# A change to a kernel

A Trainium2 kernel in raw Bass. Each change is traced through the code before it is run; then its result is given, and at the end why.

## The inputs

From the reference program:

~~~python
D_MODEL = 1024
BATCH = 1
SEQ = 512
DEPTH = 2
N_A = DEPTH // 2
N_B = DEPTH - N_A
POOL_WINDOWS = (2, 4, 8, 16)
POOL_GROUP = D_MODEL // len(POOL_WINDOWS)
N_HEADS = 16
HEAD_DIM = 64
N_KV_GROUPS = 4
HEADS_PER_GROUP = N_HEADS // N_KV_GROUPS
CMP_STRIDE = 16
CMP_LEN = 2 * CMP_STRIDE
CMP_HIDDEN = 128
SLC_BLOCK = 64
N_SELECT = 16
WINDOW = 512
Q_BLOCK = 64
N_BRANCH = 3
ROPE_THETA = 500000.0
ROT_DIM = HEAD_DIM // 4
D_FF = 2816
CONV_W = 3
PLE_DIM = 256
EPS = 1e-6
NEG = -1e30
FORCE_SCORE = 1e4
N_Q_HEADS = 8
N_KV_HEADS = 2
GROUP = N_Q_HEADS // N_KV_HEADS
WINDOW_2 = 128
ATTN_BLOCK = WINDOW_2
Q_WIDTH = N_Q_HEADS * HEAD_DIM
KV_WIDTH = N_KV_HEADS * HEAD_DIM
NUM_BUCKETS = 32
MAX_DISTANCE = 128
CONV_CHANNELS = D_MODEL // 2
CONV_WIDTH = 31
EVEN_IN = Q_WIDTH + 2 * KV_WIDTH + 2 * CONV_CHANNELS
EVEN_CAT = Q_WIDTH + CONV_CHANNELS
LRU_WIDTH = D_MODEL
LRU_HEADS = 8
LRU_BLOCK = LRU_WIDTH // LRU_HEADS
LRU_CONV_WIDTH = 4
RG_LRU_C = 8.0
RMS_EPS = 1e-6
LN_EPS = 1e-5
def setup_inputs(seed=0):
    out = dict(first_inputs(seed))
    for name, value in second_inputs(seed + 1).items():
        if name != "x":
            out[name + "_2"] = value
    return out
def setup_inputs(seed=0):
    import zlib
    import numpy as np
    out = dict(_drawn_inputs(seed))
    spreads = {}
    factors = {'norm_kv': 4.431,
     'cmp_pos_k': 8.0,
     'ffn_conv_b': 2.669,
     'norm_ple': 5.079,
     'norm_ffn1_2': 4.685,
     'norm_mix_2': 3.375,
     'norm_ffn2_2': 5.568,
     'attn_sinks_2': 27.675,
     'conv_ln_g_2': 22.066,
     'conv_ln_b_2': 22.727,
     'gate_a_b_2': 47.764,
     'gate_x_b_2': 31.503,
     'norm_final_2': 22.041,
     'conv_b_b_2': 8.0,
     'lru_conv_b_2': 4.387,
     'rel_bias_2': 3.17}
    for name, (base, spread) in spreads.items():
        noise = np.random.default_rng([zlib.crc32(name.encode()), seed]).standard_normal(out[name].shape)
        drawn = base * np.exp(spread * noise) if base else spread * noise
        out[name] = jnp.asarray(drawn.astype(out[name].dtype))
    for name, factor in factors.items():
        out[name] = (out[name] * factor).astype(out[name].dtype)
    return out
~~~

## The kernel

This version passes the check below. Parts that the changes do not touch are left out, as marked.

~~~python
from contextlib import ExitStack
import concourse.bass as bass
import numpy as np
from concourse import mybir
F32 = mybir.dt.float32
F32R = mybir.dt.float32r
BF16 = mybir.dt.bfloat16
I32 = mybir.dt.int32
ALU = mybir.AluOpType
ACT = mybir.ActivationFunctionType
AX = mybir.AxisListType.X
P = 128
T = 512
NT = T // P
D = 1024
ND = D // P
DFF = 2816
NF = DFF // P
HALF_F = NF // 2
SLOT = 16
# ... lines 21 to 23 left out
HD = 64
QK_SCALE = HD ** -0.5
# ... lines 26 to 28 left out
CS = 16
NCMP = T // CS - 1
NC = 32
TAPS = 31
PAD = 3
CC = 4
# ... lines 35 to 49 left out
VC, _at = {}, 0
for _name, _n in VEC_LIST:
    VC[_name] = _at
    _at += _n
NVEC = _at
# ... lines 55 to 64 left out
J0, TILES, SEGS_BEFORE = {}, [], [0]
for _name, _jobs, _tiles, _segs in STAGES:
    J0[_name] = len(TILES)
# ... lines 68 to 76 left out
PREP_OF = {n: i for i, n in enumerate(PREPS)}
H_COUNT = {}
_at = 0
for _name in PREPS:
    H_COUNT[_name] = _at
    if _name in GAIN:
        _at += ND
ACC_READS = {"pool": 0, "up": 44, "down": 0, "ple": 16, "kproj": 8, "vproj": 4, "gates": 2, "qproj": 8, "wout": 0,
             "ein": 12, "einv": 5, "rec": 8, "lgate": 0, "ogate": 8}
FREE0, _at = {}, 4
for _name, _, _, _ in STAGES:
    FREE0[_name] = _at
    _at += ACC_READS[_name.rstrip("0123456789")]
STAGE_ORDER = []
# ... lines 91 to 97 left out
NEXT_PREP = {"pool": "up0", "down0": "ple0", "ple0": "kv", "wout0": "up1", "down1": "ple1", "ple1": "final1",
             "final1": "up2", "down2": "mixe", "wout1": "up3", "down3": "up4", "down4": "mixo", "wout2": "up5",
             "down5": "final2"}
BAND = P + CS
# ... lines 102 to 115 stand in the diff
    return sum(NT - kb for kb in USES[x]) * P
def use_at(x, kb):
    return sum(NT - k for k in USES[x] if k < kb) * P
# ... lines 119 to 121 left out
def x_before(prep):
    return ND * PREP_OF[prep]
# ... lines 124 to 133 left out
def build(nc, a, stop_after=None):
    with ExitStack() as ctx:
        def sb(name, shape, dt=F32, to=ctx):
            return to.enter_context(nc.sbuf_tensor(name, shape, dt))
        def sem(name):
            return ctx.enter_context(nc.semaphore(name))
        x = sb("x", [P, ND, T])
        with ExitStack() as part:
# ... lines 142 to 147 stand in the diff
        w_hi = [sb(f"w_hi{s}", [P, SLOT * P], F32R) for s in range(2)]
        w_lo = [sb(f"w_lo{s}", [P, SLOT * P], F32R) for s in range(2)]
        vec = sb("vec", [P, NVEC])
        rs = sb("rs", [P, T])
        sq_sum = sb("sq_sum", [P, T])
# ... lines 153 to 155 left out
        sq = sb("sq", [P, T])
        silu_g = sb("silu_g", [P, T])
        hid = sb("hid", [P, 2, T])
        ones = sb("ones", [P, P])
        ident = sb("ident", [P, P])
        eps = sb("eps", [P, 2])
# ... lines 162 to 176 left out
        with ExitStack() as part:
# ... lines 178 to 207 left out
            with ExitStack() as sub:
                rcos = sb("rcos", [P, T], to=sub)
                rsin = sb("rsin", [P, T], to=sub)
# ... lines 211 to 231 stand in the diff
            rc = sb("rc", [P, ND, T], to=part)
            ra = sb("ra", [P, ND, T], to=part)
# ... lines 234 to 238 left out
        bank = [ctx.enter_context(nc.psum_tensor(f"bank{i}", [P, T], F32)) for i in range(8)]
        STAT, CONV_A, CONV_G, MISC, LN = 4, 5, 6, 7, 7
# ... lines 241 to 245 left out
        w_hi_done, w_lo_done = sem("w_hi_done"), sem("w_lo_done")
        const_set = sem("const_set")
        ident_set = sem("ident_set")
        seg_done = sem("seg_done")
        acc_free = sem("acc_free")
        x_ready = sem("x_ready")
        h_hi_done, h_lo_done = sem("h_hi_done"), sem("h_lo_done")
# ... lines 253 to 268 left out
        rs_turned, rs_col_done = sem("rs_turned"), sem("rs_col_done")
# ... lines 270 to 281 left out
        qk_done, max_done, nmax_done, exp_done = sem("qk_done"), sem("max_done"), sem("nmax_done"), sem("exp_done")
        fac_done, scaled, scaled_a, turned = sem("fac_done"), sem("scaled"), sem("scaled_a"), sem("turned")
        kept_v, kept_a, pv_done = sem("kept_v"), sem("kept_a"), sem("pv_done")
# ... lines 285 to 291 stand in the diff
        lam_vec, lam_act, lgate_done, g_sig, lru_act, lru_vec, lru_pool = (
# ... lines 293 to 298 stand in the diff
        enabled = STAGE_ORDER if stop_after is None else STAGE_ORDER[:STAGE_ORDER.index(stop_after) + 1]
        n_jobs = max([J0[s] + JOBS_OF[s] for s in enabled if s in J0])
# ... lines 301 to 304 left out
        def _(sp):
# ... lines 306 to 309 left out
            sp.dma_start(vec[:], a["vec"]).then_inc(vec_loaded, 16)
            def load(stage, q, u):
                j = J0[stage] + u
                n = TILES[j] * P
                if j >= 1:
                    sp.wait_ge(w_lo_done, J0[stage] + q - 1)
# ... lines 316 to 373 left out
        def _(pe):
            def three(out, wh, wl, mh, ml, first, final):
                pe.matmul(out, wh, mh, start=first, stop=False)
                pe.matmul(out, wh, ml, start=False, stop=False)
                return pe.matmul(out, wl, mh, start=False, stop=final)
            def tile_of(slot, n):
                return w_hi[slot][:, n * P:(n + 1) * P], w_lo[slot][:, n * P:(n + 1) * P]
# ... lines 381 to 439 left out
            def dense(stage, q, hi, lo, ready, base, residual=None, after=None, chunks=ND, banks=4):
                j = J0[stage] + q
                pe.wait_ge(w_lo_done, j + 1)
                for g in range(2):
                    n = 2 * q + g
                    if residual is None:
                        pe.wait_ge(acc_free, FREE0[stage] + n + 1 - banks)
                    elif n >= 4:
                        pe.wait_ge(x_ready, x_before(residual) + n - 3)
                    for k in range(ND):
                        if n == 0 and k < chunks:
                            pe.wait_ge(ready, base + k + 1)
                        mm = three(bank[n % banks][:], *tile_of(j % 2, g * ND + k), hi[:, k], lo[:, k], k == 0, k == ND - 1)
                    mm.then_inc(seg_done, 1)
                    if after is not None:
                        after(n)
# ... lines 456 to 598 left out
                def qk(u, i):
                    s, b, g = unit(u)
                    t = T_ORDER[i]
                    n, cols = (t + 1) * P, slice(t * P, (t + 1) * P)
                    if u == 0 and i == 0:
                        pe.wait_ge(k_done, 8)
                        pe.wait_ge(k_hi_done, 16)
                        pe.wait_ge(k_lo_done, 8)
                        pe.wait_ge(cs_vec, NT)
                        pe.wait_ge(acc_free, FREE0["qproj"] + 8)
                    if b == 0 and i == 0:
                        pe.wait_ge(q_lo_done, s + 1)
                    if u >= 1:
                        pe.wait_ge(u_exp, 4 * (u - 1) + i + 1)
                    out = bank[t][:, 0:n]
                    pe.matmul(out, oq[:, s, cols], kst[:, b, g, 0, 0:n], start=True, stop=False)
                    pe.matmul(out, oq[:, s, cols], kst[:, b, g, 1, 0:n], start=False, stop=False)
                    pe.matmul(bank[t][:, cols], mask_bf[:, 0], mask_bf[:, 1], start=False, stop=True).then_inc(u_qk, 1)
                def turn(u, x):
                    n = 3 * u + x
                    if x == 0:
                        pe.wait_ge(u_scaled, NT * (u + 1))
                    if n >= 2:
                        pe.wait_ge(u_lo, n - 1)
                    else:
                        pe.wait_ge(cs_lo, n + 3)
                    for kb in USES[x]:
                        for t in range(kb, NT):
                            at, to = t * (t + 1) // 2 * P + kb * P, use_at(x, kb) + (t - kb) * P
                            mm = pe.transpose(bank[4 + n % 2][:, to:to + P], probs[u % 3][:, at:at + P], ident[:])
                    mm.then_inc(u_turned, 1)
                def pv(u, x):
                    s, b, g = unit(u)
                    n, out = 3 * u + x, bank[6 + s % 2]
                    if b == 0 and x == 0 and s >= 2:
                        pe.wait_ge(o_sum, s - 1)
                    if n == 0:
                        pe.wait_ge(acc_free, FREE0["vproj"] + NT)
                    pe.wait_ge(u_lo, n + 1)
                    for kb in USES[x]:
                        at = n % SLOTS * T + use_at(x, kb)
                        wide = slice(at, at + (NT - kb) * P)
                        pe.matmul(out[:, kb * P:T], vst[:, kb, b, g], p_hi_ring[:, wide], start=b == 0 and kb == 0, stop=False)
                        mm = pe.matmul(out[:, kb * P:T], vst[:, kb, b, g], p_lo_ring[:, wide], start=False, stop=False)
                    mm.then_inc(u_pv, 1)
# ... lines 644 to 676 left out
            def even():
# ... lines 678 to 683 left out
                pe.wait_ge(w_lo_done, j + 1)
                pe.wait_ge(acc_free, FREE0["einv"] - 3)
                for k in range(ND):
                    mm = three(bank[0][:], *tile_of(j % 2, k), h_hi[:, k], h_lo[:, k], k == 0, k == ND - 1)
                mm.then_inc(seg_done, 1)
                for t in range(NT):
                    pe.wait_ge(acc_free, FREE0["einv"] + t - 2)
                    cols = slice(t * P, (t + 1) * P)
# ... lines 692 to 695 left out
                    mm.then_inc(seg_done, 1)
                pe.wait_ge(diag_vec, 1)
                turn_rs(PREP_OF["mixe"] + 1)
                pe.wait_ge(diag_in, 16)
                for i in range(4):
                    if i >= 2:
# ... lines 702 to 753 stand in the diff
                          after=lambda n: stats("mixo") if n == 0 else None)
                def lru_gates(c):
                    j = J0["lgate"]
# ... lines 757 to 767 left out
                pe.wait_ge(w_lo_done, J0["lgate"] + 1)
# ... lines 769 to 771 left out
            for stage in enabled:
# ... lines 773 to 788 left out
                elif stage == "rec":
                    odd()
                elif stage == "final2":
                    stats("final2")
                elif stage == "wout0":
# ... lines 794 to 802 stand in the diff
                        dense(stage, q, r_hi, r_lo, y_lo, 0, residual="up5")
        @block.scalar
        def _(act):
            def split_w(j, count=None, segs=None):
                if j >= n_jobs:
                    return
                act.wait_ge(w_loaded[j % 2], 16 * (j // 2 + 1) if count is None else count)
                if j >= 2:
                    act.wait_ge(seg_done, SEGS_BEFORE[j - 1] if segs is None else segs)
                n = TILES[j] * P
                act.activation(w_hi[j % 2][:, 0:n], w_raw[j % 2][:, 0:n], ACT.Copy).then_inc(w_hi_done, 1)
            def wait_apart(s, count):
                act.wait_ge(s, count)
                if not isinstance(count, int):
                    act.wait_ge(const_set, 3)
            def root(prep):
                n = PREP_OF[prep]
                act.wait_ge(stat_done, n + 1)
                act.activation(rs[:], bank[STAT][:], ACT.Sqrt, bias=eps[:, 0:1], scale=1.0 / D).then_inc(root_done, 1)
# ... lines 822 to 1014 left out
            def attention():
# ... lines 1016 to 1042 left out
                for u in range(UNITS + 6):
# ... lines 1044 to 1061 left out
                    if u == 1:
# ... lines 1063 to 1068 left out
                        for r in range(4):
                            rows = slice(32 * r, 32 * (r + 1))
                            src = vcm[rows, r % 2::2].unsqueeze(2).broadcast_to([32, 2, 2, HD])
                            to = vcw[rows, r::4, 0:HD].rearrange("p (i j) d -> p i j d", i=2)
                            act.activation(to, src, ACT.Copy).then_inc(vc_hi_done, 1)
            def residual(stage):
# ... lines 1075 to 1079 left out
            def even():
                for c in range(6):
                    split_w(J0["ein"] + c + 1)
                    if c == 0:
                        root("mixe")
# ... lines 1085 to 1134 stand in the diff
                                .then_inc(ln_act, 1)
                        for c in range(CC):
                            act.wait_ge(ln_act, 2 + c)
                            act.activation(e_hi[:, CC + c], cy[:, c], ACT.Copy).then_inc(ln_hi, 1)
            def odd():
                act.wait_ge(lam_vec, 1)
                act.activation(lt[:, 1], lt[:, 0], ACT.Exp, scale=-1.0).then_inc(lam_act, 1)
                for q in range(4):
# ... lines 1143 to 1145 left out
                    for g in range(2):
                        c = 2 * q + g
                        act.wait_ge(acc_free, FREE0["rec"] + c + 1)
                        act.activation(rc[:, c], taps_in[:, g, PAD:], ACT.Identity, bias=col("lru_b", c),
                                       scale=col("lru_w", 3 * ND + c)).then_inc(r_seed, 1)
                        act.wait_ge(r_tap, 3 * c + 3)
                        act.activation(r_hi[:, c], rc[:, c], ACT.Copy).then_inc(rc_hi, 1)
# ... lines 1153 to 1218 left out
        def _(dve):
# ... lines 1220 to 1597 left out
            def add_halves(s):
                c, half = s // 2, s % 2
                if half == 0 and c >= 2:
                    dve.wait_ge(o_lo_done, c - 1)
# ... lines 1602 to 1604 left out
            def residual(stage):
                nxt = NEXT_PREP[stage]
                for q in range(4):
                    split_w(J0[stage] + q + 1)
                    for m in (2 * q, 2 * q + 1):
                        dve.wait_ge(seg_done, SEG0[stage] + m + 1)
                        add_to_x(nxt, m, bank[m % 4][:], 1.0)
                        split_x(nxt, m)
            def final(prep, gain, done, base):
                norm_factors(prep)
                for m in range(ND):
                    dve.scalar_tensor_tensor(out=x[:, m], in0=x[:, m], scalar=col(gain, m), in1=rs[:], op0=ALU.mult,
# ... lines 1617 to 1637 stand in the diff
                    if q == 0:
                        norm_factors("mixe")
                    for n in (2 * q, 2 * q + 1):
                        dve.wait_ge(seg_done, SEG0["ein"] + n + 1)
                        c = n // 2
                        to = eq[:, n - 8] if n >= 8 else hid[:, c % 2] if n % 2 == 0 else taps_in[:, c % 2, PAD:]
                        dve.tensor_tensor(to, bank[n % 4][:], rs[:], ALU.mult).then_inc(acc_free, 1)
                    if q < 4:
# ... lines 1646 to 1732 stand in the diff
                                .then_inc(ln_lo, 1)
            def odd():
                lam = vec[:, VC["lam"]:VC["lam"] + ND]
                count = 0
                def step(ins):
                    nonlocal count
                    ins.then_inc(lam_vec, 1)
                    count += 1
                    dve.wait_ge(lam_vec, count)
# ... lines 1742 to 1844 left out
        def _(pool):
# ... lines 1846 to 1890 left out
            def attention():
# ... lines 1892 to 1894 left out
                for u in range(UNITS + 6):
                    if 1 <= u <= UNITS:
                        s, b, g = unit(u - 1)
                        st = stat4[:, (u - 1) % 2]
# ... lines 1899 to 1901 left out
                        pool.tensor_tensor(st[:, 3], st[:, 2], gates[:, :, (1 + b) * NH + s], ALU.mult).then_inc(u_fac, 1)
                        pool.wait_ge(u_fac, u)
                        for t in T_ORDER:
                            at, n = t * (t + 1) // 2 * P, (t + 1) * P
                            e = probs[(u - 1) % 3][:, at:at + n]
                            pool.tensor_scalar(e, e, st[:, 3, t:t + 1], 1.0, ALU.mult, ALU.mult).then_inc(u_scaled, 1)
                    if u >= 9 and u % 4 == 1:
                        out_lo((u - 9) // 4)
# ... lines 1910 to 1939 stand in the diff
                    for c in range(ND):
                        if k == 0:
# ... lines 1942 to 1947 left out
            for stage in enabled:
# ... lines 1949 to 1952 left out
                elif stage == "kproj":
                    rope_cos()
# ... lines 1955 to 1961 stand in the diff
                    squares(NEXT_PREP[stage])
def constants():
    c, freq = np.zeros((P, 3 * P), np.float32), np.zeros(P, np.float32)
    c[:, 0:P] = np.eye(P)
    half = HD // 8
# ... lines 1967 to 1974 left out
def pool_bands():
    since = np.arange(BAND)[None, :] - np.arange(P)[:, None]
    out = np.zeros((2, len(POOL_WINDOWS), P, BAND), np.float32)
    for g, w in enumerate(POOL_WINDOWS):
        inside = (since >= 0) & (since < w)
        count = np.minimum(np.arange(BAND) + 1, w).astype(np.float32)
# ... lines 1981 to 1985 left out
    end = CS * np.arange(NC) + 2 * CS - 1
# ... lines 1987 to 2023 left out
    cols = lambda v: np.asarray(v).reshape(-1, P).T
# ... lines 2025 to 2063 left out
    glu = np.stack([ga, gb], 1).transpose(0, 2, 1, 3, 4).reshape(4, P, SLOT * P)
# ... lines 2065 to 2099 left out
~~~

## The check

Each version is built for the chip and then run in the instruction-level simulator with its race detector on. The run must end, and the outputs must be finite and agree with the reference within bounds. A version can fail by a data race, a semaphore race, a deadlock, NaN or inf, wrong values, a read of memory that it has not written, or a refusal by the build. The simulator fills memory that was never written with NaN and refuses most reads of bytes that still belong to an earlier tile.

## Change 1, to the kernel above

~~~diff
--- before.py
+++ after.py
@@ -102,14 +102,14 @@
 HALF_POOL = SLOT * P // 2
 ROPE_FREE = [FREE0["kproj"] + 5 + _r for _r in range(4)] + [None] + [FREE0["qproj"] + 1 + _r for _r in range(8)]
 CS_SHIFTED, CS_DONE = NT + 2 * 2 + 1, NT + 2 * 7 + 1
-UNIT_ORDER_PE = (("qk", 0), ("turn", 0), ("qk", 1), ("pv", 3), ("turn", 1), ("qk", 2), ("pv", 0), ("turn", 2),
-                 ("pv", 1), ("qk", 3), ("turn", 3), ("pv", 2))
 T_ORDER = (0, 2, 3, 1)
 USES = ((0,), (1,), (2, 3))
 SLOTS = 4
 CS_BANKS = (2, 3, 4, 7)
 E_UNITS = 8
-LN_AT = (5, 7)
+E_SPANS = (4 * P, 3 * P)
+PE_TAPS = 21
+TAPS_AT, TAPS_EACH, LN_AT = 1, 5, (6, 8)
 UNITS = 2 * NH
 LAM_STEPS = 18
 def use_span(x):
@@ -142,6 +142,7 @@
             kst = sb("kst", [P, 2, NG, 2, T], F32R, to=part)
         with ExitStack() as part:
             eprobs = [sb(f"eprobs{i}", [P, NT, 2 * P], to=part) for i in range(3)]
+            eturned = [sb(f"eturned{i}", [P, 7 * P], to=part) for i in range(3)]
         h_hi = sb("h_hi", [P, ND, T], F32R)
         h_lo = sb("h_lo", [P, ND, T], F32R)
         w_raw = [sb(f"w_raw{s}", [P, SLOT * P]) for s in range(2)]
@@ -211,21 +212,27 @@
             o_f = [sb(f"o_f{i}", [P, T], to=part) for i in range(2)]
         with ExitStack() as part:
             e_hi = sb("e_hi", [P, ND, T], F32R, to=part)
-            e_lo = sb("e_lo", [P, ND, T], F32R, to=part)
-            eq = sb("eq", [P, 5, T], to=part)
-            ev = sb("ev", [P, NT, P], to=part)
-            e_rs = sb("e_rs", [P, NT], to=part)
-            ebias = sb("ebias", [P, 8, 2 * P], to=part)
-            glu = sb("glu", [P, CC, TAPS - 1 + T], to=part)
-            cy = sb("cy", [P, CC, T], to=part)
-            estat = sb("estat", [P, 2, 4, NT], to=part)
-            sinks = sb("sinks", [P, 8], to=part)
             with ExitStack() as sub:
+                ebias = sb("ebias", [P, 8, 2 * P], to=sub)
                 relb = sb("relb", [32, 8], to=sub)
                 onehot = sb("onehot", [32, BLOCK_F + 1], to=sub)
                 outside = sb("outside", [8, BLOCK_F + 1], to=sub)
                 diag = sb("diag", [8, BLOCK_F + 1], to=sub)
                 flip = sb("flip", [P, P], to=sub)
+            e_lo = sb("e_lo", [P, ND, T], F32R, to=part)
+            eq = sb("eq", [P, 4, T], to=part)
+            kz = sb("kz", [P, 2, T], to=part)
+            vz = sb("vz", [P, 2, NT, P], to=part)
+            e_rs = sb("e_rs", [P, NT], to=part)
+            glu = sb("glu", [P, CC, TAPS - 1 + T], to=part)
+            cy = sb("cy", [P, CC, T], to=part)
+            tap_diag = sb("tap_diag", [P, PE_TAPS, P], to=part)
+            eb_hi = sb("eb_hi", [P, 8, 2 * P], F32R, to=part)
+            eb_lo = sb("eb_lo", [P, 8, 2 * P], F32R, to=part)
+            ident_r = sb("ident_r", [P, P], F32R, to=part)
+            estat = sb("estat", [P, 2, 4, NT], to=part)
+            sinks = sb("sinks", [P, 8], to=part)
+            nsinks = sb("nsinks", [P, 8], to=part)
         with ExitStack() as part:
             r_hi = sb("r_hi", [P, ND, T], F32R, to=part)
             r_lo = sb("r_lo", [P, ND, T], F32R, to=part)
@@ -285,7 +292,9 @@
         o_hi_done, o_lo_done = sem("o_hi_done"), sem("o_lo_done")
         e_loaded, diag_mm, diag_vec, diag_out, diag_in, flipped, bias_kept = (
             sem(n) for n in ("e_loaded", "diag_mm", "diag_vec", "diag_out", "diag_in", "flipped", "bias_kept"))
-        glu_sig, glu_done, y_seed, y_tap, y_tap_p = (sem(n) for n in ("glu_sig", "glu_done", "y_seed", "y_tap", "y_tap_p"))
+        glu_sig, glu_done, y_seed, y_tap, y_made = (sem(n) for n in ("glu_sig", "glu_done", "y_seed", "y_tap", "y_made"))
+        bias_hi, ident_kept, taps_made, zeroed = sem("bias_hi"), sem("ident_kept"), sem("taps_made"), sem("zeroed")
+        k_kept, v_kept, sinks_neg = sem("k_kept"), sem("v_kept"), sem("sinks_neg")
         ln_add, ln_mm, ln_vec, ln_sq, ln_act, ln_hi, ln_lo = (
             sem(n) for n in ("ln_add", "ln_mm", "ln_vec", "ln_sq", "ln_act", "ln_hi", "ln_lo"))
         u_done, r_seed, r_tap, rc_hi, rc_lo = (sem(n) for n in ("u_done", "r_seed", "r_tap", "rc_hi", "rc_lo"))
@@ -293,6 +302,7 @@
             sem(n) for n in ("lam_vec", "lam_act", "lgate_done", "g_sig", "lru_act", "lru_vec", "lru_pool"))
         gel_done, y_done, y_hi, y_lo, e_norm, glu_zero = (sem(n) for n in ("gel_done", "y_done", "y_hi", "y_lo", "e_norm", "glu_zero"))
         out_ready, stored = sem("out_ready"), sem("stored")
+        squares_of = (hid[:, 0], hid[:, 1], sq[:], silu_g[:])
         def col(name, m):
             at = VC[name] + m
             return vec[:, at:at + 1] if isinstance(at, int) else vec[:, bass.ds(at, 1)]
@@ -702,52 +712,108 @@
                         pe.wait_ge(bias_kept, i - 1)
                     pe.matmul(bank[5 + i % 2][:], flip[:], ebias[:, 2 * i:2 * i + 2].rearrange("p h s -> p (h s)"),
                               start=True, stop=True).then_inc(flipped, 1)
-                pe.wait_ge(acc_free, FREE0["einv"] + 5)
                 def qk(u, t):
                     r, half = u // 2, u % 2
-                    rows = slice(half * HD, (half + 1) * HD)
                     lo, n = (0, P) if t == 0 else ((t - 1) * P, 2 * P)
+                    cols = slice(2 * P - n, 2 * P)
+                    if u == 0 and t == 0:
+                        pe.wait_ge(bias_kept, 4)
+                        pe.wait_ge(ident_kept, 1)
+                        pe.wait_ge(k_kept, 2)
+                        pe.wait_ge(v_kept, NT)
+                        pe.wait_ge(zeroed, 2)
                     if u >= 1:
-                        pe.wait_ge(scaled, 4 * (u - 1) + t + 1)
-                    pe.matmul(bank[t][:, 0:n], eq[rows, r, t * P:(t + 1) * P], eq[rows, 4, lo:lo + n],
-                              start=True, stop=True).then_inc(qk_done, 1)
-                def turn(u, t):
-                    n = 4 * u + t
-                    pe.wait_ge(e_norm, n + 1)
-                    if n >= 2:
-                        pe.wait_ge(kept_a, n - 1)
-                    for b in range(0 if t else 1, 2):
-                        mm = pe.transpose(bank[4 + t % 2][:, b * P:(b + 1) * P], eprobs[u % 3][:, t, b * P:(b + 1) * P],
-                                          ident[:])
+                        pe.wait_ge(exp_done, 5 * (u - 1) + t + 1)
+                    out = bank[t][:, 0:n]
+                    pe.matmul(out, ident_r[:], eb_hi[:, u, cols], start=True, stop=False)
+                    pe.matmul(out, ident_r[:], eb_lo[:, u, cols], start=False, stop=False)
+                    pe.matmul(out, eq[:, r, t * P:(t + 1) * P], kz[:, half, lo:lo + n], start=False, stop=True).then_inc(qk_done, 1)
+                def turn(u, x):
+                    if x == 0:
+                        pe.wait_ge(e_norm, 4 * (u + 1))
+                    if u >= 1:
+                        pe.wait_ge(kept_a, 2 * (u - 1) + x + 1)
+                    for kb in (2 * x, 2 * x + 1):
+                        for t in range(kb, min(kb + 2, NT)):
+                            to, at = (kb % 2 * 2 + t - kb) * P, P if t == kb else 0
+                            mm = pe.transpose(bank[4 + x][:, to:to + P], eprobs[u % 3][:, t, at:at + P], ident[:])
                     mm.then_inc(turned, 1)
-                def pv(u, t):
+                def pv(u, x):
                     r, half = u // 2, u % 2
-                    out = bank[6][half * HD:(half + 1) * HD, t * P:(t + 1) * P]
-                    if half == 0 and t == 0 and r:
+                    if half == 0 and x == 0 and r:
                         pe.wait_ge(o_lo_done, ND + r)
-                    pe.wait_ge(kept_a, 4 * u + t + 1)
-                    for b in range(0 if t else 1, 2):
-                        mm = pe.matmul(out, ev[:, t - 1 + b, half * HD:(half + 1) * HD],
-                                       hid[:, t % 2, b * P:(b + 1) * P], start=(b == 0 or t == 0), stop=b == 1)
+                    pe.wait_ge(kept_a, 2 * u + x + 1)
+                    for kb in (2 * x, 2 * x + 1):
+                        n, at = min(2, NT - kb) * P, x * 4 * P + kb % 2 * 2 * P
+                        mm = pe.matmul(bank[6][:, kb * P:kb * P + n], vz[:, half, kb], eturned[u % 3][:, at:at + n],
+                                       start=half == 0 and kb == 0, stop=half == 1 and kb == NT - 1, skip_group_check=True)
                     mm.then_inc(pv_done, 1)
+                def taps(first, last):
+                    for tap in range(first, min(last, PE_TAPS)):
+                        if tap == 0:
+                            pe.wait_ge(taps_made, 1)
+                            pe.wait_ge(glu_zero, 1)
+                            pe.wait_ge(glu_done, CC)
+                            pe.wait_ge(rs_col_done, 2)
+                        mm = pe.matmul(bank[MISC][:], tap_diag[:, tap], glu[:, CC - 1, tap:tap + T], start=tap == 0,
+                                       stop=tap == PE_TAPS - 1)
+                        if tap == PE_TAPS - 1:
+                            mm.then_inc(y_made, 1)
+                def layer_sums(i):
+                    if i == 0:
+                        pe.wait_ge(y_tap, 3 * (TAPS - 1) + TAPS - PE_TAPS)
+                    else:
+                        pe.wait_ge(ln_vec, CC)
+                    for c in range(CC):
+                        if i:
+                            pe.wait_ge(ln_sq, c + 1)
+                        mm = pe.matmul(bank[LN][:], ones[:], (cy[:, c], squares_of[c])[i], start=c == 0, stop=c == CC - 1)
+                    mm.then_inc(ln_mm, 1)
+                made = 0
                 for u in range(E_UNITS + 3):
-                    now, back = u < E_UNITS, 2 <= u < E_UNITS + 2
-                    for part, t in UNIT_ORDER_PE:
-                        if part == "qk" and now:
-                            qk(u, t)
-                        elif part == "turn" and back:
-                            turn(u - 2, t)
-                        elif part == "pv" and t == 3 and u >= 3:
-                            pv(u - 3, t)
-                        elif part == "pv" and t < 3 and back:
-                            pv(u - 2, t)
+                    now, back, last = u < E_UNITS, 2 <= u < E_UNITS + 2, u >= 3
+                    if now:
+                        qk(u, 0)
+                        qk(u, 1)
+                    if back:
+                        turn(u - 2, 0)
+                    if last:
+                        pv(u - 3, 0)
+                    if u >= TAPS_AT:
+                        taps(made, made + TAPS_EACH // 2)
+                        made += TAPS_EACH // 2
+                    if now:
+                        qk(u, 2)
+                        qk(u, 3)
+                    if back:
+                        turn(u - 2, 1)
+                    if last:
+                        pv(u - 3, 1)
+                    if u >= TAPS_AT:
+                        taps(made, made + TAPS_EACH - TAPS_EACH // 2)
+                        made += TAPS_EACH - TAPS_EACH // 2
                     if u in LN_AT:
-                        i = LN_AT.index(u)
-                        pe.wait_ge(ln_add, 4 * i + 4)
-                        if i:
-                            pe.wait_ge(ln_vec, CC)
-                        pe.matmul(bank[LN][:], ones[:], sq[:] if i == 0 else sq_sum[:], start=True, stop=True)\
-                            .then_inc(ln_mm, 1)
+                        layer_sums(LN_AT.index(u))
+            def even_output():
+                stage = "wout1"
+                for pair in range(2):
+                    for part, chunks in enumerate((range(CC, ND), range(CC))):
+                        for n in range(4 * pair, 4 * pair + 4):
+                            j = J0[stage] + n // 2
+                            if part == 0:
+                                pe.wait_ge(w_lo_done, j + 1)
+                                if pair:
+                                    pe.wait_ge(x_ready, x_before("up3") + n - 3)
+                            for k in chunks:
+                                if pair == 0 and n == 0:
+                                    if part == 0:
+                                        pe.wait_ge(ln_lo, k - CC + 1)
+                                    else:
+                                        pe.wait_ge(o_lo_done, ND + k + 1)
+                                mm = three(bank[n % 4][:], *tile_of(j % 2, n % 2 * ND + k), e_hi[:, k], e_lo[:, k],
+                                           part == 0 and k == CC, part == 1 and k == CC - 1)
+                            if part:
+                                mm.then_inc(seg_done, 1)
             def odd():
                 for q in range(4):
                     dense("rec", q, h_hi, h_lo, h_lo_done, H_COUNT["mixo"],
@@ -794,9 +860,7 @@
                     for q in range(4):
                         dense(stage, q, o_hi, o_lo, o_lo_done, 0, residual="up1")
                 elif stage == "wout1":
-                    pe.wait_ge(ln_lo, 4)
-                    for q in range(4):
-                        dense(stage, q, e_hi, e_lo, o_lo_done, ND, residual="up3", chunks=4)
+                    even_output()
                 elif stage == "wout2":
                     pe.wait_ge(acc_free, FREE0["ogate"] + ND)
                     for q in range(4):
@@ -1085,50 +1149,55 @@
                     if c < 4:
                         act.wait_ge(acc_free, FREE0["ein"] + 2 * c + 2)
                         act.activation(taps_in[:, c % 2, PAD:], taps_in[:, c % 2, PAD:], ACT.Sigmoid).then_inc(glu_sig, 1)
-                        act.wait_ge(glu_done, c + 1)
-                        act.activation(cy[:, c], glu[:, c, TAPS - 1:], ACT.Identity, bias=col("cb_b", c),
-                                       scale=col("cb_w", (TAPS - 1) * CC + c)).then_inc(y_seed, 1)
+                    if 1 <= c < 4:
+                        act.wait_ge(glu_done, c)
+                        act.activation(cy[:, c - 1], glu[:, c - 1, TAPS - 1:], ACT.Identity, bias=col("cb_b", c - 1),
+                                       scale=col("cb_w", (TAPS - 1) * CC + c - 1)).then_inc(y_seed, 1)
+                act.activation(ident_r[:], ident[:], ACT.Copy).then_inc(ident_kept, 1)
                 split_w(J0["wout1"])
+                for i in range(4):
+                    act.wait_ge(flipped, i + 1)
+                    act.activation(eb_hi[:, 2 * i:2 * i + 2].rearrange("p h s -> p (h s)"), bank[5 + i % 2][:], ACT.Copy,
+                                   scale=1.0 / QK_SCALE).then_inc(bias_hi, 1)
                 def exps(u):
                     st = estat[:, u % 2]
                     act.wait_ge(nmax_done, u + 1)
+                    if u >= 3:
+                        act.wait_ge(turned, 2 * (u - 2))
                     for t in range(NT):
-                        cols = slice(P if t == 0 else 0, 2 * P)
-                        e = eprobs[u % 3][:, t, cols]
-                        act.activation(e, e, ACT.Exp, bias=st[:, 1, t:t + 1], accum_out=st[:, 2, t:t + 1])\
-                            .then_inc(exp_done, 1)
+                        n = P if t == 0 else 2 * P
+                        act.activation(eprobs[u % 3][:, t, 2 * P - n:], bank[t][:, 0:n], ACT.Exp, bias=st[:, 1, t:t + 1],
+                                       scale=QK_SCALE, accum_out=st[:, 2, t:t + 1]).then_inc(exp_done, 1)
                     act.activation(st[:, 0], st[:, 1], ACT.Exp, bias=sinks[:, u:u + 1]).then_inc(exp_done, 1)
-                def keep(u, t):
-                    n = 4 * u + t
-                    act.wait_ge(turned, n + 1)
-                    if n >= 2:
-                        act.wait_ge(pv_done, n - 1)
-                    cols = slice(P if t == 0 else 0, 2 * P)
-                    act.activation(hid[:, t % 2, cols], bank[4 + t % 2][:, cols], ACT.Copy).then_inc(kept_a, 1)
-                for u in range(E_UNITS + 3):
-                    if u == LN_AT[1] + 1:
-                        act.wait_ge(ln_mm, 2)
-                        act.activation(silu_g[:], bank[LN][:], ACT.Sqrt, bias=eps[:, 1:2], scale=1.0 / (CC * P))\
-                            .then_inc(ln_act, 1)
-                    if 2 <= u < E_UNITS + 2:
-                        for t in (0, 1):
-                            keep(u - 2, t)
-                    if u >= 4 and u % 2 == 0:
-                        r = (u - 4) // 2
-                        act.wait_ge(pv_done, 8 * (r + 1))
+                def keep(u, x):
+                    act.wait_ge(turned, 2 * u + x + 1)
+                    if u >= 3:
+                        act.wait_ge(pv_done, 2 * (u - 3) + x + 1)
+                    at, n = x * 4 * P, E_SPANS[x]
+                    act.activation(eturned[u % 3][:, at:at + n], bank[4 + x][:, 0:n], ACT.Copy).then_inc(kept_a, 1)
+                for u in range(E_UNITS + 4):
+                    now, back = u < E_UNITS, 2 <= u < E_UNITS + 2
+                    if back:
+                        keep(u - 2, 0)
+                    if u >= 5 and u % 2 == 1:
+                        r = (u - 5) // 2
+                        act.wait_ge(pv_done, 4 * (r + 1))
                         act.activation(e_hi[:, r], bank[6][:], ACT.Copy).then_inc(o_hi_done, 1)
-                    if 2 <= u < E_UNITS + 2:
-                        for t in (2, 3):
-                            keep(u - 2, t)
-                    if u < E_UNITS:
+                    if back:
+                        keep(u - 2, 1)
+                    if now:
                         exps(u)
+                    if u == LN_AT[0] - 1:
+                        act.wait_ge(y_made, 1)
+                        act.activation(cy[:, CC - 1], bank[MISC][:], ACT.Identity, bias=col("cb_b", CC - 1)).then_inc(y_seed, 1)
                     if u == LN_AT[0] + 1:
                         for c in range(CC):
                             act.wait_ge(ln_vec, c + 1)
-                            if c >= 1:
-                                act.wait_ge(ln_add, 4 + c)
-                            act.activation(sq[:], cy[:, c], ACT.Square).then_inc(ln_sq, 1)
-                    if u == LN_AT[1] + 2:
+                            act.activation(squares_of[c], cy[:, c], ACT.Square).then_inc(ln_sq, 1)
+                    if u == LN_AT[1]:
+                        act.wait_ge(ln_mm, 2)
+                        act.activation(rs[:], bank[LN][:], ACT.Sqrt, bias=eps[:, 1:2], scale=1.0 / (CC * P)).then_inc(ln_act, 1)
+                    if u == LN_AT[1] + 1:
                         for c in range(CC):
                             act.wait_ge(ln_vec, CC + 2 + c)
                             act.activation(cy[:, c], cy[:, c], ACT.Silu, bias=col("ln_b", c), scale=col("ln_g", c))\
@@ -1617,21 +1686,22 @@
                                              op1=ALU.mult).then_inc(done, 1)
                     dve.wait_ge(done, base + m + 1)
             def even():
-                todo = [(1, tap) for tap in range(TAPS - 1)] + [(c, tap) for tap in range(TAPS - 1) for c in (2, 3)]
-                taps_made = 0
+                todo = [(0, tap) for tap in range(TAPS - 1)]
+                todo += [(c, tap) for tap in range(TAPS - 1) for c in (1, 2)] + [(CC - 1, tap) for tap in range(PE_TAPS, TAPS)]
+                place = {step: i for i, step in enumerate(todo)}
+                tapped_now = 0
                 def conv_taps(count):
-                    nonlocal taps_made
-                    for i in range(taps_made, min(taps_made + count, len(todo))):
-                        c, tap = todo[i]
-                        if tap == 0:
+                    nonlocal tapped_now
+                    for c, tap in todo[tapped_now:tapped_now + count]:
+                        if (c, tap - 1) in place:
+                            dve.wait_ge(y_tap, place[c, tap - 1] + 1)
+                        else:
                             dve.wait_ge(glu_zero, 1)
                             dve.wait_ge(glu_done, c + 1)
                             dve.wait_ge(y_seed, c + 1)
-                        else:
-                            dve.wait_ge(y_tap, i - 1 if c > 1 else i)
                         dve.scalar_tensor_tensor(out=cy[:, c], in0=glu[:, c, tap:tap + T], scalar=col("cb_w", tap * CC + c),
                                                  in1=cy[:, c], op0=ALU.mult, op1=ALU.add).then_inc(y_tap, 1)
-                    taps_made += count
+                    tapped_now += count
                 dve.memset(glu[:, :, 0:TAPS - 1], 0.0).then_inc(glu_zero, 1)
                 for q in range(6):
                     split_w(J0["ein"] + q + 1)
@@ -1646,87 +1716,85 @@
                         dve.wait_ge(glu_sig, q + 1)
                         dve.tensor_tensor(glu[:, q, TAPS - 1:], hid[:, q % 2], taps_in[:, q % 2, PAD:], ALU.mult)\
                             .then_inc(glu_done, 1)
-                    if q >= 2:
+                    if q >= 1:
                         conv_taps(8)
                 dve.wait_ge(diag_mm, 1)
                 dve.tensor_tensor(diag[:], bank[MISC][0:8, 0:BLOCK_F + 1], outside[:], ALU.add).then_inc(diag_vec, 1)
+                dve.wait_ge(e_loaded, 16 * 5)
+                dve.tensor_scalar(nsinks[:], sinks[:], -1.0, None, ALU.mult).then_inc(sinks_neg, 1)
+                dve.wait_ge(zeroed, 1)
                 dve.wait_ge(seg_done, SEG0["einv"] + 1)
-                dve.tensor_tensor(eq[:, 4], bank[0][:], rs[:], ALU.mult).then_inc(acc_free, 1)
-                conv_taps(10)
+                for half in range(2):
+                    rows = slice(half * HD, (half + 1) * HD)
+                    dve.tensor_tensor(kz[rows, half], bank[0][rows], rs[rows], ALU.mult).then_inc(k_kept, 1)
+                dve.wait_ge(k_kept, 2)
+                dve.sem_inc(acc_free, 1)
+                conv_taps(8)
                 dve.wait_ge(rs_turned, 2)
                 dve.tensor_copy(e_rs[:], bank[MISC][:].rearrange("p (t q) -> p t q", t=NT)[:, :, 0]).then_inc(rs_col_done, 1)
                 dve.wait_ge(rs_col_done, 2)
+                dve.wait_ge(zeroed, 2)
                 for t in range(NT):
                     dve.wait_ge(seg_done, SEG0["einv"] + t + 2)
-                    dve.tensor_scalar(ev[:, t], bank[(t + 1) % 4][:, 0:P], e_rs[:, t:t + 1], None, ALU.mult)\
-                        .then_inc(acc_free, 1)
+                    for half in range(2):
+                        cols = slice(half * HD, (half + 1) * HD)
+                        ins = dve.tensor_scalar(vz[:, half, t, cols], bank[(t + 1) % 4][:, cols], e_rs[:, t:t + 1], None, ALU.mult)
+                    ins.then_inc(v_kept, 1)
                 for i in range(4):
-                    dve.wait_ge(flipped, i + 1)
-                    dve.tensor_copy(ebias[:, 2 * i:2 * i + 2].rearrange("p h s -> p (h s)"), bank[5 + i % 2][:])\
-                        .then_inc(bias_kept, 1)
+                    dve.wait_ge(bias_hi, i + 1)
+                    pair = slice(2 * i, 2 * i + 2)
+                    dve.scalar_tensor_tensor(out=eb_lo[:, pair].rearrange("p h s -> p (h s)"), in0=bank[5 + i % 2][:],
+                                             scalar=1.0 / QK_SCALE, in1=eb_hi[:, pair].rearrange("p h s -> p (h s)").bitcast(F32),
+                                             op0=ALU.mult, op1=ALU.subtract).then_inc(bias_kept, 1)
                     conv_taps(1)
-                dve.wait_ge(bias_kept, 4)
                 split_w(J0["wout1"])
-                def bias(u, t):
-                    cols = slice(P if t == 0 else 0, 2 * P)
-                    if u >= 3 and t == 0:
-                        dve.wait_ge(turned, 4 * (u - 2))
-                    dve.wait_ge(qk_done, 4 * u + t + 1)
-                    dve.scalar_tensor_tensor(out=eprobs[u % 3][:, t, cols], in0=bank[t][:, 0:P if t == 0 else 2 * P],
-                                             scalar=QK_SCALE, in1=ebias[:, u, cols], op0=ALU.mult, op1=ALU.add)\
-                        .then_inc(scaled, 1)
-                def maxima(u):
+                def maxima(u, ts):
                     st = estat[:, u % 2]
-                    for t in range(NT):
-                        cols = slice(P if t == 0 else 0, 2 * P)
-                        dve.wait_ge(scaled, 4 * u + t + 1)
-                        dve.tensor_reduce(st[:, 0, t:t + 1], eprobs[u % 3][:, t, cols], AX, ALU.max).then_inc(max_done, 1)
-                    dve.wait_ge(max_done, 4 * u + 4)
-                    dve.tensor_scalar(st[:, 1], st[:, 0], sinks[:, u:u + 1], -1.0, ALU.max, ALU.mult).then_inc(nmax_done, 1)
-                def factor(u, k):
+                    for t in ts:
+                        dve.wait_ge(qk_done, 4 * u + t + 1)
+                        dve.tensor_reduce(st[:, 0, t:t + 1], bank[t][:, 0:P if t == 0 else 2 * P], AX, ALU.max, negate=True)\
+                            .then_inc(max_done, 1)
+                    if NT - 1 in ts:
+                        dve.wait_ge(max_done, 4 * u + 4)
+                        dve.wait_ge(sinks_neg, 1)
+                        dve.tensor_scalar(st[:, 1], st[:, 0], QK_SCALE, nsinks[:, u:u + 1], ALU.mult, ALU.min).then_inc(nmax_done, 1)
+                def factor(u):
                     st = estat[:, u % 2]
-                    if k == 0:
-                        dve.wait_ge(exp_done, 5 * (u + 1))
-                        dve.tensor_tensor(st[:, 2], st[:, 2], st[:, 0], ALU.add).then_inc(fac_done, 1)
-                    else:
-                        dve.wait_ge(fac_done, 2 * u + 1)
-                        dve.reciprocal(st[:, 3], st[:, 2]).then_inc(fac_done, 1)
-                def scale(u, t):
-                    dve.wait_ge(fac_done, 2 * u + 2)
-                    e = eprobs[u % 3][:, t, P if t == 0 else 0:]
-                    dve.tensor_scalar(e, e, estat[:, u % 2, 3, t:t + 1], None, ALU.mult).then_inc(e_norm, 1)
+                    dve.wait_ge(exp_done, 5 * (u + 1))
+                    if u >= 2:
+                        dve.wait_ge(e_norm, 4 * (u - 1))
+                    dve.tensor_tensor(st[:, 2], st[:, 2], st[:, 0], ALU.add).then_inc(fac_done, 1)
+                    dve.wait_ge(fac_done, 2 * u + 1)
+                    dve.reciprocal(st[:, 3], st[:, 2]).then_inc(fac_done, 1)
                 def keep_o(r):
                     dve.wait_ge(o_hi_done, ND + r + 1)
                     dve.tensor_tensor(e_lo[:, r], bank[6][:], e_hi[:, r].bitcast(F32), ALU.subtract)\
                         .then_inc(o_lo_done, 1)
-                for u in range(E_UNITS + 3):
-                    now, back = u < E_UNITS, 1 <= u <= E_UNITS
-                    if u == LN_AT[0] + 1:
+                for u in range(E_UNITS + 4):
+                    now = u < E_UNITS
+                    if now:
+                        maxima(u, (0, 1))
+                    conv_taps(4)
+                    if now:
+                        maxima(u, (2, 3))
+                    if u >= 5 and u % 2 == 1:
+                        keep_o((u - 5) // 2)
+                    conv_taps(4)
+                    if now:
+                        factor(u)
+                    if u == LN_AT[0]:
+                        conv_taps(len(todo))
                         dve.wait_ge(ln_mm, 1)
                         for c in range(CC):
                             dve.scalar_tensor_tensor(out=cy[:, c], in0=bank[LN][:], scalar=-1.0 / (CC * P), in1=cy[:, c],
                                                      op0=ALU.mult, op1=ALU.add).then_inc(ln_vec, 1)
-                    if back:
-                        factor(u - 1, 0)
-                        factor(u - 1, 1)
-                    for t in range(NT):
-                        if now:
-                            bias(u, t)
-                        if back:
-                            scale(u - 1, t)
-                        if t == 1 and u >= 4 and u % 2 == 0:
-                            keep_o((u - 4) // 2)
-                    if now:
-                        maxima(u)
-                    if u <= LN_AT[0]:
-                        conv_taps(8)
-                    if u == LN_AT[1] + 1:
+                    if u == LN_AT[1]:
                         dve.wait_ge(ln_act, 1)
-                        dve.reciprocal(silu_g[:], silu_g[:]).then_inc(ln_vec, 1)
+                        dve.reciprocal(rs[:], rs[:]).then_inc(ln_vec, 1)
                         dve.wait_ge(ln_vec, CC + 1)
                         for c in range(CC):
-                            dve.tensor_tensor(cy[:, c], cy[:, c], silu_g[:], ALU.mult).then_inc(ln_vec, 1)
-                    if u == LN_AT[1] + 3:
+                            dve.tensor_tensor(cy[:, c], cy[:, c], rs[:], ALU.mult).then_inc(ln_vec, 1)
+                    if u == LN_AT[1] + 1:
                         for c in range(CC):
                             dve.wait_ge(ln_hi, c + 1)
                             dve.tensor_tensor(e_lo[:, CC + c], cy[:, c], e_hi[:, CC + c].bitcast(F32), ALU.subtract)\
@@ -1910,30 +1978,19 @@
             def out_lo(c):
                 pool.wait_ge(o_hi_done, c + 1)
                 pool.tensor_tensor(o_lo[:, c], o_f[c % 2][:], o_hi[:, c].bitcast(F32), ALU.subtract).then_inc(o_lo_done, 1)
-            def convolution_branch():
-                pool.wait_ge(glu_zero, 1)
-                pool.wait_ge(glu_done, 1)
-                pool.wait_ge(y_seed, 1)
-                for tap in range(TAPS - 1):
-                    if tap:
-                        pool.wait_ge(y_tap_p, 2 * tap)
-                    pool.tensor_scalar(sq[:], glu[:, 0, tap:tap + T], col("cb_w", tap * CC), None, ALU.mult)\
-                        .then_inc(y_tap_p, 1)
-                    pool.wait_ge(y_tap_p, 2 * tap + 1)
-                    pool.tensor_tensor(cy[:, 0], cy[:, 0], sq[:], ALU.add).then_inc(y_tap_p, 1)
-                pool.wait_ge(y_tap_p, 2 * (TAPS - 1))
-                pool.wait_ge(y_tap, 3 * (TAPS - 1))
-                pool.tensor_copy(sq[:], cy[:, 0]).then_inc(ln_add, 1)
-                for c in range(1, CC):
-                    pool.wait_ge(ln_add, c)
-                    pool.tensor_tensor(sq[:], sq[:], cy[:, c], ALU.add).then_inc(ln_add, 1)
-                for c in range(CC):
-                    pool.wait_ge(ln_sq, c + 1)
-                    if c == 0:
-                        pool.tensor_copy(sq_sum[:], sq[:]).then_inc(ln_add, 1)
-                    else:
-                        pool.wait_ge(ln_add, 4 + c)
-                        pool.tensor_tensor(sq_sum[:], sq_sum[:], sq[:], ALU.add).then_inc(ln_add, 1)
+            def even():
+                pool.wait_ge(h_lo_done, H_COUNT["mixe"] + 1)
+                pool.memset(kz[:], 0.0).then_inc(zeroed, 1)
+                pool.memset(vz[:], 0.0).then_inc(zeroed, 1)
+                at = VC["cb_w"] + CC - 1
+                taps = vec[:, at:at + CC * (PE_TAPS - 1) + 1:CC].unsqueeze(2).broadcast_to([P, PE_TAPS, P])
+                pool.tensor_tensor(tap_diag[:], ident[:].unsqueeze(1).broadcast_to([P, PE_TAPS, P]), taps, ALU.mult)\
+                    .then_inc(taps_made, 1)
+                for u in range(E_UNITS):
+                    pool.wait_ge(fac_done, 2 * u + 2)
+                    for t in range(NT):
+                        e = eprobs[u % 3][:, t, P if t == 0 else 0:]
+                        pool.tensor_scalar(e, e, estat[:, u % 2, 3, t:t + 1], 1.0, ALU.mult, ALU.mult).then_inc(e_norm, 1)
                 pool.wait_ge(ln_mm, 2)
             def recurrence_inputs():
                 for k in range(2):
@@ -1955,7 +2012,7 @@
                 elif stage == "attn":
                     attention()
                 elif stage == "ein":
-                    convolution_branch()
+                    even()
                 elif stage == "rec":
                     recurrence_inputs()
                 elif stage in NEXT_PREP:
~~~

### Trace

1. The hunks, in order.
 - Constants: `UNIT_ORDER_PE` goes; `E_SPANS`, `PE_TAPS = 21`, `TAPS_AT = 1`, `TAPS_EACH = 5`, `LN_AT = (6, 8)` arrive.
 - SBUF: `eturned` x3 is added beside `eprobs`; `ebias` moves into the `sub` stack with `relb`, `onehot`, `outside`, `diag`, `flip`; `kz`, `vz`, `tap_diag`, `eb_hi`, `eb_lo`, `ident_r`, `nsinks` are new; `eq` shrinks to 4 and `ev` goes.
 - Semaphores: `y_made`, `bias_hi`, `ident_kept`, `taps_made`, `zeroed`, `k_kept`, `v_kept`, `sinks_neg`.
 - PE: new `qk`, `turn`, `pv`, `taps`, `layer_sums`, `even_output`.
 - ACT: `cy` seeds shift by one, `eb_hi`, `exps` from PSUM, `keep` into `eturned`, squares, layer norm root in `rs`.
 - DVE: tap list, `kz`/`vz` writes, `eb_lo`, `maxima`, `factor`, layer norm.
 - Pool: memsets, `tap_diag`, scaling of `eprobs`.

2. Aliasing of the `sub` stack. `ebias`, `relb`, `onehot`, `outside`, `diag`, `flip` are freed before `e_lo`, so `e_lo`, `eq` and perhaps `kz` share their bytes. `ebias` takes 8*256*4 = 8192 bytes; `e_lo` takes 8*512*4 = 16384. The others take 32, (BLOCK_F+1)*4 three times, and 512 bytes. With `diag[:]` fitting in a bank of 512 columns, BLOCK_F+1 is at most 512, so each is at most 2048 bytes. The sum is at most 8192+32+6144+512 = 14880, below 16384. The sub group lies inside `e_lo`. First `e_lo` writes are `keep_o(0)` at u=5 and `ln_lo`; both follow the `flipped` matmuls through `bias_kept` and `qk`. That closes the question whether `eq` overwrites `ebias`.

3. `acc_free` counts. Stage `einv` has 5 reads. The old code incremented it once for K and four times for V. The new code does `dve.sem_inc(acc_free, 1)` after `k_kept` 2, but the V loop ends with `ins.then_inc(v_kept, 1)`, with no `acc_free`. PE's V loop waits `pe.wait_ge(acc_free, FREE0["einv"] + t - 2)` for t = 0..3, the largest being FREE0+1. FREE0["einv"] is reached by the 12 `ein` reads, and +1 by the K increment. Those waits pass.
 The next stage after `einv` in the count is `rec`, whose FREE0 is `_at` after adding `ACC_READS["einv"]` = 5. `ACC_READS` stands in the printed lines as `"einv": 5` and no hunk alters it. `dense("rec")` with banks 4 waits `FREE0["rec"] + n - 3`: for n = 0, FREE0["rec"]-3 = FREE0["einv"]+2. The value after the stage is FREE0["einv"]+1.

4. Does something else supply the missing four? The question is whether any printed line increments `acc_free` in `even` after K. The DVE hunk's remaining lines increment `rs_col_done`, `v_kept`, `bias_kept`, `max_done`, `nmax_done`, `fac_done`, `o_lo_done`, `ln_vec`, `ln_lo` and, through `conv_taps` and `split_w`, `y_tap` and `w_lo_done`. ACT's increment `glu_sig`, `ident_kept`, `bias_hi`, `exp_done`, `kept_a`, `o_hi_done`, `y_seed`, `ln_sq`, `ln_act`, `ln_hi` and, through `split_w`, `w_hi_done`. Pool's increment `zeroed`, `taps_made`, `e_norm`. `even_output` increments only `seg_done`. The FREE0 table starts at 4 and adds per stage in `STAGES` order, and the stages between (`wout1`, `up3`, ...) matter: `up` has 44 reads, so `up3` comes directly after.
 Thus FREE0["up3"] = FREE0["einv"]+5 while the count at that point is FREE0["einv"]+1.

5. Does the shortage hang? For a dense stage with four rotating banks, segment n needs FREE0+n-3. Segment 0 would need FREE0["einv"]+2, but the count is +1 and nothing from `up3` can be read before its first segment completes. The `up` matmul code is left out, so its exact wait is not visible. The visible `dense` rule is used by `rec`: `pe.wait_ge(acc_free, FREE0["rec"] + 0 + 1 - 4)`. Even if `up` stages did not wait, the count at `rec` would be four short unless later extra increments existed: the value needed is FREE0["rec"]-3, the value had is FREE0["rec"]-4. Segment 0 of `rec` therefore waits for one more, which only `rec`'s own reader supplies. ACT's `act.wait_ge(acc_free, FREE0["rec"] + c + 1)` needs more still.

6. Other places, briefly. `kz` is written half by half: `kz[rows, half]` for rows 64..127 starts at partition 64, legal, and the zeros come from Pool's `zeroed` 1. `zeroed` is waited at 1 and at 2 with both increments from Pool; the skill's GPSIMD page says cores are not ordered between instructions, but an instruction completes only when all eight finish. Whether value 1 could be met by the second memset is a question: completion on a core-wise queue is in order, each core finishing the first share earlier, so value 1 means the first.

7. PSUM in `pv`: bank 6 starts with `half == 0 and kb == 0`, n = 2*128 columns, clearing the bank's bits. kb=1 writes columns 128..383: 128..255 add, 256..383 overwrite with clear bits. kb=3 writes 384..511. Half 1 adds with zero columns of `vz` for the other half. Spans: x=0 has 2+2 blocks = 4P, x=1 has 2+1 = 3P, matching `E_SPANS`.

8. Bank 7 is `MISC` and `LN`. `taps` starts at u=1 after `rs_col_done` 2 and ends when made passes 21: five per u, u=1..5 gives 25, so tap 20 is issued at u=5. ACT reads `y_made` at u=5 (`LN_AT[0] - 1`). `layer_sums(0)` at u=6 waits `y_tap` 3*30+10 = 100, and the fourth chunk's first DVE tap waits `y_seed` 4, so bank 7 is read before it. `todo` holds 30+60+10 = 100 entries. DVE's run: 8 for q=1..5 is 40, +8, +4 = 52, then 8 per u for u=0..5 gives 100. Chunk 3 starts at index 90, reached within u=4 (indices 84..91), where DVE waits `y_seed` 4.

9. That wait is tested for a cycle. Counts: before u=0, 52; u=0 ends 60; u=4 covers 84..91. In the first `conv_taps(4)` of u=4, indices 84..87; in the second, 88..91, so index 90 falls after `maxima(4, (2, 3))` and before `factor(4)`. DVE stops there for `y_seed` 4. ACT issues it at u=5 after `exps(5)`, which needs `act.wait_ge(nmax_done, 6)`. `nmax_done` 6 comes from DVE's `maxima(5, (2, 3))`, issued after index 90. DVE waits on ACT and ACT waits on DVE. Rechecking the end of the q loop: `if q >= 1` over `range(6)` is q=1..5, 40 taps; the `conv_taps(8)` after K gives 48; four `conv_taps(1)` give 52. At u=0..3, 32 more gives 84. Index 90 is the first of `(CC - 1, tap)` with tap 21, since `(3, 20)` is not in `place`, and it takes the `else` arm with `dve.wait_ge(y_seed, c + 1)` = 4.

10. Could `y_seed` reach 4 otherwise? Seeds for c = 1..3 in ACT's first loop give three, and the fourth is only the `LN_AT[0] - 1` = 5 line.

11. The two findings are ranked. The cycle of step 9 is within stage `ein`, on every schedule, because both queues are in order. The `acc_free` shortage of steps 3 to 5 is met later and also ends in a wait never satisfied, subject to left-out lines in the table. Both point at a run that stops; the forecast is that DVE stands at `y_seed` 4 while ACT stands at `nmax_done` 6.

Verdict before the run: it deadlocks (chance of passing: 4 in 100).

### Result

The version deadlocked.

~~~text
DeadlockException: Deadlock detected!
simulate(): machine quiescent with 19 timeline(s) still parked — deadlock:
  core 0 I-11200: parked on SemWait { wait: SyncWait { sync_type: semaphore, id: 200, ant_name: Some("turned"), wait_mode: sem_ge_imm, wait_value: Some(8), wait_reg: None }, receive_overhead_ns: 4 }
  core 0 I-14558: parked on SemWait { wait: SyncWait { sync_type: semaphore, id: 215, ant_name: Some("y_seed"), wait_mode: sem_ge_imm, wait_value: Some(4), wait_reg: None }, receive_overhead_ns: 7 }
  core 0 I-16302: parked on SemWait { wait: SyncWait { sync_type: semaphore, id: 197, ant_name: Some("fac_done"), wait_mode: sem_ge_imm, wait_value: Some(10), wait_reg: None }, receive_overhead_ns: 35 }
[cut]
~~~

## Trying a fix

Step 9 has DVE's half: `y_seed` 4. But ACT stands at `turned` 8, `keep(3, 1)` at u=5, not at `nmax_done` 6. PE's line is cut; by the code `pv(2, 0)` waits there for `o_lo_done` ND+1, ahead of tap 20 and `turn(3, 1)`. That count is `keep_o(0)`, in DVE's u=5, behind index 90. Pool's `fac_done` 10 is `factor(4)`, also behind it. Delaying the taps alone leaves a loop: `maxima(5, (2, 3))` needs `qk(5, 2)`, behind `pv(2, 0)`, which needs `keep_o(0)`, issued after that `maxima`. So `if q >= 1:` must give back eight taps, moving index 90 past that `maxima`, and `keep_o` must precede it. Steps 3 to 5's four lost `acc_free` counts are restored after the V reads.

~~~diff
--- before.py
+++ after.py
@@ -1717,5 +1717,5 @@
                         dve.tensor_tensor(glu[:, q, TAPS - 1:], hid[:, q % 2], taps_in[:, q % 2, PAD:], ALU.mult)\
                             .then_inc(glu_done, 1)
-                    if q >= 1:
+                    if q >= 2:
                         conv_taps(8)
                 dve.wait_ge(diag_mm, 1)
@@ -1741,4 +1741,6 @@
                         ins = dve.tensor_scalar(vz[:, half, t, cols], bank[(t + 1) % 4][:, cols], e_rs[:, t:t + 1], None, ALU.mult)
                     ins.then_inc(v_kept, 1)
+                dve.wait_ge(v_kept, NT)
+                dve.sem_inc(acc_free, NT)
                 for i in range(4):
                     dve.wait_ge(bias_hi, i + 1)
@@ -1776,8 +1778,8 @@
                         maxima(u, (0, 1))
                     conv_taps(4)
+                    if u >= 5 and u % 2 == 1:
+                        keep_o((u - 5) // 2)
                     if now:
                         maxima(u, (2, 3))
-                    if u >= 5 and u % 2 == 1:
-                        keep_o((u - 5) // 2)
                     conv_taps(4)
                     if now:
~~~

Before u=0 there are 44 taps and before u=5 there are 84, so index 90 falls in the second `conv_taps(4)` of u=5, after `maxima(5, (2, 3))`. `keep_o(0)` needs only `pv(1, 1)` and ACT's u=5 copy, both reachable. The last eight taps fit in u=6. `acc_free` again gains five. The risk is a race or wrong value in later code that the deadlock hid; the order of waits through u=11 closes on paper. Chance of passing: 77 in 100.

The patched version passed the check.

The run confirms that the three hunks together cure the fault (not run on a chip); none was tested alone. The patch gives up the taps at q=1. "must give back eight taps" is false: six fewer before the unit loop would do, for instance in the `conv_taps(8)` after K. "needs only" is false too: ACT's copy also stands behind `keep(3, 0)`, hence `turn(3, 0)`.

## Why change 1 failed

The rule comes from the code: each engine's program reaches its waits in order, so an increment must not stand behind a wait that needs it, on its own engine or through others. Before the change, every seed that DVE's taps waited for came from ACT's `ein` loop, ahead of the units. `keep_o` stood between `bias(u, 1)` and `bias(u, 2)` and asked, through ACT's copy, for nothing behind the `pv(u - 2, 0)` that waits for it. A chip would hang too, since no increment can arrive.

The count has its own rule: beyond the 4 at which `FREE0` starts, a stage has to give `acc_free` as many increments as `ACC_READS` lists for it. The old V copies each gave one, and K gave the fifth.

The trace in hindsight. The forecast of a deadlock was right. Step 9 decided it, with index 90 and `y_seed` 4 correct. Step 11 is false on ACT's position: "ACT stands at `nmax_done` 6"; it stands earlier, in `keep(3, 1)`. Step 9's link through `nmax_done` 6 is true of the program order and also closes a cycle, but the trace missed the wait of `pv(2, 0)`, hence the second cycle through `qk(5, 2)`. Step 2's first claim that `eq` and perhaps `kz` share the freed bytes is false by its own sum, which fits inside `e_lo`. Step 3's "The next stage after `einv` in the count is `rec`" is false by the run order that `NEXT_PREP` shows (`"wout1": "up3"`, `"down3": "up4"`, `"down4": "mixo"`), and it contradicts step 4; the order in `STAGES` itself is left out, so the stage that would first meet the shortage is not certain. The `acc_free` shortage of four is a further fault by the printed counts; no run tested it alone, and the patched version restores the four.

To carry over. When work is spread over a software-pipelined loop on several engines, list for each wait that is new, or whose place or increment has moved, the loop trip that issues its increment, and every wait ahead of that increment on its own engine, including buffer-release waits such as `o_lo_done`; then follow each of those waits in the same way.
